# Step offsets of the differential-attention phase and of the transposes of its output, in the first block's slab schedule

A Trainium2 kernel in raw Bass, reviewed for correctness before it was run.

## The reference

~~~python
import math
import jax, jax.numpy as jnp
from jax import lax
import numpy as np
D_MODEL = 1024
BATCH = 1
SEQ = 256
DEPTH = 1
RET_HEADS = 8
RET_DK = 64
RET_DV = 128
RET_CHUNK = 128
DIFF_HEADS = 8
DIFF_DK = 64
DIFF_DV = 2 * DIFF_DK
Q_BLOCK = 128
EPS = 1e-6
RET_QK = RET_HEADS * RET_DK
RET_V = RET_HEADS * RET_DV
DIFF_QK = DIFF_HEADS * 2 * DIFF_DK
DIFF_V = DIFF_HEADS * DIFF_DV
IN_SPLITS = (RET_QK, RET_QK, RET_V, RET_V, DIFF_QK, DIFF_QK, DIFF_V, DIFF_V, D_MODEL, D_MODEL)
N_IN = 2 * RET_QK + 2 * RET_V + 2 * DIFF_QK + 2 * DIFF_V + 2 * D_MODEL
def rms_norm(x, g):
    xf = x.astype(jnp.float32)
    xf = xf * lax.rsqrt(jnp.mean(xf * xf, axis=-1, keepdims=True) + EPS)
    return xf * g.astype(jnp.float32)
def retention(q, k, v):
    B, S, H, dk = q.shape
    dv = v.shape[-1]
    C = RET_CHUNK
    n = S // C
    log_gamma = jnp.log1p(-jnp.exp2(-5.0 - jnp.arange(H, dtype=jnp.float32)))
    pos = jnp.arange(C, dtype=jnp.float32)
    rel = pos[:, None] - pos[None, :]
    inner_decay = jnp.where(rel >= 0, jnp.exp(jnp.maximum(rel, 0.0)[None] * log_gamma[:, None, None]), 0.0)
    q_decay = jnp.exp((pos + 1.0)[None] * log_gamma[:, None])
    k_decay = jnp.exp((C - 1.0 - pos)[None] * log_gamma[:, None])
    chunk_decay = jnp.exp(C * log_gamma)
    def to_chunks(t):
        return t.astype(jnp.float32).reshape(B, n, C, H, t.shape[-1]).transpose(1, 0, 3, 2, 4)
    qc = to_chunks(q)
    kc = to_chunks(k) * (dk ** -0.5)
    vc = to_chunks(v)
    def step(state, inp):
        qi, ki, vi = inp
        scores = jnp.einsum('bhnd,bhmd->bhnm', qi, ki) * inner_decay
        out = (jnp.einsum('bhnm,bhme->bhne', scores, vi)
               + jnp.einsum('bhnd,bhde->bhne', qi, state) * q_decay[..., None])
        state = (state * chunk_decay[:, None, None]
                 + jnp.einsum('bhmd,bhme->bhde', ki * k_decay[..., None], vi))
        return state, out
    state0 = jnp.zeros((B, H, dk, dv), jnp.float32)
    _, out = lax.scan(step, state0, (qc, kc, vc))
    return out.transpose(1, 0, 3, 2, 4).reshape(B, S, H, dv)
def diff_attention(q, k, v, lam):
    B, S, H, _, dk = q.shape
    slopes = jnp.exp2(-8.0 * jnp.arange(1, H + 1, dtype=jnp.float32) / H)
    q = q.astype(jnp.float32) * (dk ** -0.5)
    k = k.astype(jnp.float32)
    v = v.astype(jnp.float32)
    outs = []
    for i in range(S // Q_BLOCK):
        start, end = i * Q_BLOCK, (i + 1) * Q_BLOCK
        qb = q[:, start:end]
        kb = k[:, :end]
        vb = v[:, :end]
        dist = (jnp.arange(start, end)[:, None] - jnp.arange(end)[None, :]).astype(jnp.float32)
        s = jnp.einsum('bqhjd,bkhjd->bhjqk', qb, kb) - slopes[None, :, None, None, None] * dist
        s = jnp.where(dist >= 0, s, -jnp.inf)
        p = jax.nn.softmax(s, axis=-1)
        a = p[:, :, 0] - lam * p[:, :, 1]
        outs.append(jnp.einsum('bhqk,bkhe->bqhe', a, vb))
    return jnp.concatenate(outs, axis=1)
def first_inputs(seed: int = 0) -> dict:
    key = jax.random.key(seed)
    ks = jax.random.split(key, 15)
    f32 = jnp.float32
    n = lambda k, s: jax.random.normal(k, s, f32)
    return {
        "x": n(ks[0], (BATCH, SEQ, D_MODEL)),
        "norm_g": 1.0 + 0.02 * n(ks[1], (DEPTH, D_MODEL)),
        "w_in": n(ks[2], (DEPTH, D_MODEL, N_IN)) * D_MODEL ** -0.5,
        "ret_norm_g": 1.0 + 0.02 * n(ks[3], (DEPTH, RET_V)),
        "ret_w_o": n(ks[4], (DEPTH, RET_V, D_MODEL)) * RET_V ** -0.5,
        "diff_q_norm_g": 1.0 + 0.02 * n(ks[5], (DEPTH, DIFF_DK)),
        "diff_k_norm_g": 1.0 + 0.02 * n(ks[6], (DEPTH, DIFF_DK)),
        "diff_lq1": 0.1 * n(ks[7], (DEPTH, DIFF_DK)),
        "diff_lk1": 0.1 * n(ks[8], (DEPTH, DIFF_DK)),
        "diff_lq2": 0.1 * n(ks[9], (DEPTH, DIFF_DK)),
        "diff_lk2": 0.1 * n(ks[10], (DEPTH, DIFF_DK)),
        "diff_sub_norm_g": 1.0 + 0.02 * n(ks[11], (DEPTH, DIFF_V)),
        "diff_w_o": n(ks[12], (DEPTH, DIFF_V, D_MODEL)) * DIFF_V ** -0.5,
        "w_out": n(ks[13], (DEPTH, D_MODEL, D_MODEL)) * D_MODEL ** -0.5,
    }
def first_block(x, norm_g, w_in, ret_norm_g, ret_w_o, diff_q_norm_g, diff_k_norm_g,
              diff_lq1, diff_lk1, diff_lq2, diff_lk2, diff_sub_norm_g, diff_w_o, w_out):
    B, S, _ = x.shape
    split_idx = [int(v) for v in np.cumsum(IN_SPLITS)[:-1]]
    for l in range(DEPTH):
        h = rms_norm(x, norm_g[l]).astype(x.dtype)
        z = jnp.einsum('bsd,dn->bsn', h, w_in[l])
        (q_r, k_r, v_r, gate_r, q_d, k_d, v_d, gate_d,
         mg_r, mg_d) = jnp.split(z, split_idx, axis=-1)
        o_r = retention(q_r.reshape(B, S, RET_HEADS, RET_DK),
                        k_r.reshape(B, S, RET_HEADS, RET_DK),
                        v_r.reshape(B, S, RET_HEADS, RET_DV))
        o_r = rms_norm(o_r, ret_norm_g[l].reshape(RET_HEADS, RET_DV)).reshape(B, S, RET_V)
        o_r = (o_r * jax.nn.silu(gate_r.astype(jnp.float32))).astype(x.dtype)
        y_r = jnp.einsum('bse,ed->bsd', o_r, ret_w_o[l])
        lam_init = 0.8 - 0.6 * math.exp(-0.3 * l)
        lam = (jnp.exp(jnp.sum(diff_lq1[l].astype(jnp.float32) * diff_lk1[l].astype(jnp.float32)))
               - jnp.exp(jnp.sum(diff_lq2[l].astype(jnp.float32) * diff_lk2[l].astype(jnp.float32)))
               + lam_init)
        qd = rms_norm(q_d.reshape(B, S, DIFF_HEADS, 2, DIFF_DK), diff_q_norm_g[l])
        kd = rms_norm(k_d.reshape(B, S, DIFF_HEADS, 2, DIFF_DK), diff_k_norm_g[l])
        o_d = diff_attention(qd, kd, v_d.reshape(B, S, DIFF_HEADS, DIFF_DV), lam)
        o_d = rms_norm(o_d, diff_sub_norm_g[l].reshape(DIFF_HEADS, DIFF_DV)) * (1.0 - lam_init)
        o_d = (o_d.reshape(B, S, DIFF_V) * jax.nn.silu(gate_d.astype(jnp.float32))).astype(x.dtype)
        y_d = jnp.einsum('bse,ed->bsd', o_d, diff_w_o[l])
        m = jax.nn.sigmoid(mg_r) * y_r + jax.nn.sigmoid(mg_d) * y_d
        x = (x + jnp.einsum('bsd,de->bse', m, w_out[l])).astype(x.dtype)
    return x
DEPTH_2 = 2
N_A = DEPTH_2 // 2
N_B = DEPTH_2 - N_A
N_HEADS = 16
HEAD_DIM = D_MODEL // N_HEADS
D_FF = 2816
CONV_WIDTH = 31
RMS_EPS = 1e-6
LN_EPS = 1e-5
HALF_STEP = 0.5
def rms_norm_2(x, g):
    xf = x.astype(jnp.float32)
    y = xf * lax.rsqrt(jnp.mean(xf * xf, axis=-1, keepdims=True) + RMS_EPS)
    return (y * g.astype(jnp.float32)).astype(x.dtype)
def layer_norm(x, g, b):
    xf = x.astype(jnp.float32)
    mu = jnp.mean(xf, axis=-1, keepdims=True)
    xc = xf - mu
    var = jnp.mean(xc * xc, axis=-1, keepdims=True)
    y = xc * lax.rsqrt(var + LN_EPS) * g.astype(jnp.float32) + b.astype(jnp.float32)
    return y.astype(x.dtype)
def swiglu_ffn(x, w_gate, w_up, w_down):
    return (jax.nn.silu(x @ w_gate) * (x @ w_up)) @ w_down
def conformer_conv(x, w_pw1, b_pw1, w_dw, b_dw, ln_g, ln_b, w_pw2, b_pw2):
    h = x @ w_pw1 + b_pw1
    a, gate = jnp.split(h, 2, axis=-1)
    h = a * jax.nn.sigmoid(gate)
    h = lax.conv_general_dilated(
        h, w_dw[:, None, :].astype(h.dtype),
        window_strides=(1,), padding=[(CONV_WIDTH - 1, 0)],
        dimension_numbers=('NWC', 'WIO', 'NWC'),
        feature_group_count=D_MODEL) + b_dw
    h = jax.nn.silu(layer_norm(h, ln_g, ln_b))
    return h @ w_pw2 + b_pw2
def split_heads(t):
    b, s, _ = t.shape
    return t.reshape(b, s, N_HEADS, HEAD_DIM).transpose(0, 2, 1, 3)
def stick_breaking_attention(q, k, v):
    s_len = q.shape[2]
    scale = HEAD_DIM ** -0.5
    outs = []
    for blk in range(s_len // Q_BLOCK):
        start = blk * Q_BLOCK
        end = start + Q_BLOCK
        qb = q[:, :, start:end]
        kb = k[:, :, :end]
        vb = v[:, :, :end]
        z = jnp.einsum('bhqd,bhkd->bhqk', qb, kb, preferred_element_type=jnp.float32) * scale
        t_pos = jnp.arange(start, end)[:, None]
        s_pos = jnp.arange(end)[None, :]
        causal = s_pos < t_pos
        log_beta = jax.nn.log_sigmoid(z)
        log_one_minus = jnp.where(causal, jax.nn.log_sigmoid(-z), 0.0)
        log_remain = lax.cumsum(log_one_minus, axis=3, reverse=True) - log_one_minus
        weights = jnp.where(causal, jnp.exp(log_beta + log_remain), 0.0)
        outs.append(jnp.einsum('bhqk,bhkd->bhqd', weights.astype(vb.dtype), vb))
    return jnp.concatenate(outs, axis=2)
def second_inputs(seed: int = 0) -> dict:
    key = jax.random.key(seed)
    ks = jax.random.split(key, 32)
    f32 = jnp.float32
    def w(k, shape, fan_in):
        return jax.random.normal(k, shape, f32) * (fan_in ** -0.5)
    def gain(k, shape):
        return 1.0 + 0.02 * jax.random.normal(k, shape, f32)
    def bias(k, shape):
        return 0.01 * jax.random.normal(k, shape, f32)
    D, F = D_MODEL, D_FF
    return {
        "x": jax.random.normal(ks[0], (BATCH, SEQ, D), f32),
        "ffn1_norm": gain(ks[1], (DEPTH_2, D)),
        "ffn1_w_gate": w(ks[2], (DEPTH_2, D, F), D),
        "ffn1_w_up": w(ks[3], (DEPTH_2, D, F), D),
        "ffn1_w_down": w(ks[4], (DEPTH_2, F, D), F),
        "mix_norm": gain(ks[5], (DEPTH_2, D)),
        "ffn2_norm": gain(ks[6], (DEPTH_2, D)),
        "ffn2_w_gate": w(ks[7], (DEPTH_2, D, F), D),
        "ffn2_w_up": w(ks[8], (DEPTH_2, D, F), D),
        "ffn2_w_down": w(ks[9], (DEPTH_2, F, D), F),
        "conv_w_pw1": w(ks[10], (N_A, D, 2 * D), D),
        "conv_b_pw1": bias(ks[11], (N_A, 2 * D)),
        "conv_w_dw": w(ks[12], (N_A, CONV_WIDTH, D), CONV_WIDTH),
        "conv_b_dw": bias(ks[13], (N_A, D)),
        "conv_ln_g": gain(ks[14], (N_A, D)),
        "conv_ln_b": bias(ks[15], (N_A, D)),
        "conv_w_pw2": w(ks[16], (N_A, D, D), D),
        "conv_b_pw2": bias(ks[17], (N_A, D)),
        "kv_norm": gain(ks[18], (D,)),
        "w_kv": w(ks[19], (D, 2 * D), D),
        "attn_w_q": w(ks[20], (N_B, D, D), D),
        "attn_w_o": w(ks[21], (N_B, D, D), D),
        "final_norm": gain(ks[22], (D,)),
    }
def second_block(x, ffn1_norm, ffn1_w_gate, ffn1_w_up, ffn1_w_down, mix_norm,
              ffn2_norm, ffn2_w_gate, ffn2_w_up, ffn2_w_down,
              conv_w_pw1, conv_b_pw1, conv_w_dw, conv_b_dw, conv_ln_g, conv_ln_b,
              conv_w_pw2, conv_b_pw2, kv_norm, w_kv, attn_w_q, attn_w_o, final_norm):
    b, s, d = x.shape
    h = x
    k_shared = None
    v_shared = None
    for layer in range(DEPTH_2):
        h = h + HALF_STEP * swiglu_ffn(rms_norm_2(h, ffn1_norm[layer]),
                                       ffn1_w_gate[layer], ffn1_w_up[layer], ffn1_w_down[layer])
        u = rms_norm_2(h, mix_norm[layer])
        if layer < N_A:
            i = layer
            h = h + conformer_conv(u, conv_w_pw1[i], conv_b_pw1[i], conv_w_dw[i], conv_b_dw[i],
                                   conv_ln_g[i], conv_ln_b[i], conv_w_pw2[i], conv_b_pw2[i])
        else:
            i = layer - N_A
            q = split_heads(u @ attn_w_q[i])
            o = stick_breaking_attention(q, k_shared, v_shared)
            o = o.transpose(0, 2, 1, 3).reshape(b, s, d)
            h = h + o @ attn_w_o[i]
        h = h + HALF_STEP * swiglu_ffn(rms_norm_2(h, ffn2_norm[layer]),
                                       ffn2_w_gate[layer], ffn2_w_up[layer], ffn2_w_down[layer])
        if layer == N_A - 1:
            kv = rms_norm_2(h, kv_norm) @ w_kv
            k_flat, v_flat = jnp.split(kv, 2, axis=-1)
            k_shared = split_heads(k_flat)
            v_shared = split_heads(v_flat)
    return rms_norm_2(h, final_norm)
def setup_inputs(seed=0):
    out = dict(first_inputs(seed))
    for name, value in second_inputs(seed + 1).items():
        if name != "x":
            out[name + "_2"] = value
    return out
def reference(
    x, norm_g, w_in, ret_norm_g, ret_w_o, diff_q_norm_g, diff_k_norm_g, diff_lq1, diff_lk1,
    diff_lq2, diff_lk2, diff_sub_norm_g, diff_w_o, w_out, ffn1_norm_2, ffn1_w_gate_2,
    ffn1_w_up_2, ffn1_w_down_2, mix_norm_2, ffn2_norm_2, ffn2_w_gate_2, ffn2_w_up_2,
    ffn2_w_down_2, conv_w_pw1_2, conv_b_pw1_2, conv_w_dw_2, conv_b_dw_2, conv_ln_g_2,
    conv_ln_b_2, conv_w_pw2_2, conv_b_pw2_2, kv_norm_2, w_kv_2, attn_w_q_2, attn_w_o_2,
    final_norm_2,
):
    x = first_block(
        x, norm_g, w_in, ret_norm_g, ret_w_o, diff_q_norm_g, diff_k_norm_g, diff_lq1, diff_lk1,
        diff_lq2, diff_lk2, diff_sub_norm_g, diff_w_o, w_out,
    )
    return second_block(
        x, ffn1_norm_2, ffn1_w_gate_2, ffn1_w_up_2, ffn1_w_down_2, mix_norm_2, ffn2_norm_2,
        ffn2_w_gate_2, ffn2_w_up_2, ffn2_w_down_2, conv_w_pw1_2, conv_b_pw1_2, conv_w_dw_2,
        conv_b_dw_2, conv_ln_g_2, conv_ln_b_2, conv_w_pw2_2, conv_b_pw2_2, kv_norm_2, w_kv_2,
        attn_w_q_2, attn_w_o_2, final_norm_2,
    )
_drawn_inputs = setup_inputs
def setup_inputs(seed=0):
    import zlib
    import numpy as np
    out = dict(_drawn_inputs(seed))
    spreads = {}
    factors = {'ret_norm_g': 8.0,
     'diff_q_norm_g': 8.0,
     'diff_k_norm_g': 8.0,
     'diff_lq1': 200.0,
     'diff_lk1': 46.352,
     'diff_lq2': 8.0,
     'diff_lk2': 8.0,
     'diff_sub_norm_g': 8.0,
     'ffn1_norm_2': 5.305,
     'mix_norm_2': 4.666,
     'ffn2_norm_2': 6.256,
     'conv_b_pw1_2': 32.222,
     'conv_b_dw_2': 22.959,
     'conv_ln_g_2': 19.764,
     'conv_ln_b_2': 39.9,
     'conv_b_pw2_2': 28.198,
     'kv_norm_2': 18.5,
     'final_norm_2': 25.778}
    for name, (base, spread) in spreads.items():
        noise = np.random.default_rng([zlib.crc32(name.encode()), seed]).standard_normal(out[name].shape)
        drawn = base * np.exp(spread * noise) if base else spread * noise
        out[name] = __import__('jax').numpy.asarray(drawn.astype(out[name].dtype))
    for name, factor in factors.items():
        out[name] = (out[name] * factor).astype(out[name].dtype)
    return out
~~~

## The kernel before

This version passed the check below.

Parts that the change does not touch are left out, as marked.

~~~python
import math
from contextlib import ExitStack
import numpy as np
import concourse.bass as bass
from concourse import mybir
F32 = mybir.dt.float32
F32R = mybir.dt.float32r
ACT = mybir.ActivationFunctionType
ALU = mybir.AluOpType
AX = mybir.AxisListType
P = 128
T = 256
TT = T // P
D = 1024
KT = D // P
CW = 512
SLOTS = 4
AHEAD = 2
SLAB_K = 4
F = 2816
FW = CW // 2
FC = F // FW
FT = F // P
DOWN_SLABS = 2 * FT // SLAB_K
FFN_SLABS = 2 * FC + DOWN_SLABS
EPS, LN_EPS = 1e-6, 1e-5
TAPS = 31
RH, RDK, RDV = 8, 64, 128
DH, DDK = 8, 64
SH, SDK = 16, 64
SP = 3
CLAMP = 40.0
LOG_GAMMA = [math.log1p(-2.0 ** (-5 - i)) for i in range(RH)]
KV_ORDER = [(c + 2 * i, half) for i in range(2) for half in range(2) for c in range(2)]
LAM_INIT = 0.8 - 0.6
FIRST_CHUNKS = 24
QR, KR, VR, QD, KD, VD, GR, MR, GD, MD, WR, WD, WO = 0, 1, 2, 4, 6, 8, 10, 12, 14, 16, 18, 20, 22
W_IN_COLS = ([0, 512, 1024, 1536] + [3072, 3584, 4096, 4608, 5120, 5632] + [2048, 2560]
# ... lines 39 to 53 left out
PLACE, SLABS = places()
HIST = TAPS - 1
WINDOW = P + HIST
SPEC_A = P
SPEC_B = 3 * (WINDOW // 2 - 1) + 2 - SPEC_A
SPEC_COLS = 2 * P
# ... lines 60 to 69 left out
        table[:, r] = analyse(k, part, own)
        table[P - HIST:, SPEC_COLS + r] = analyse(k, part, np.arange(HIST))
        for q in range(4):
            table[32 * q:32 * q + TAPS, 2 * SPEC_COLS + r] = analyse(k, part, HIST - np.arange(TAPS))
        angle = 2 * np.pi * ((k * own) % WINDOW) / WINDOW
        co, si = np.cos(angle) / WINDOW, np.sin(angle) / WINDOW
        back = co if k in (0, WINDOW // 2) else 2 * {"re": co + si, "im": si - co, "sum": -si}[part]
        half, row = divmod(r, P)
        table[row, 3 * SPEC_COLS + half * P:3 * SPEC_COLS + (half + 1) * P] = back
    table[SPEC_B, 3 * SPEC_COLS + P:] = 1.0
    return table.astype(np.float32)
GAINS = ["norm_g", "ret_norm_g", "diff_sub_norm_g", "ffn1a", "ffn1b", "mixa", "mixb", "ffn2a", "ffn2b", "kv",
         "ln_g", "ln_b"]
GROW = {n: i * KT for i, n in enumerate(GAINS)}
NG = len(GAINS) * KT
RS_X, RS_F1A, RS_MIXA, RS_F2A, RS_KV, RS_MIXB, RS_F2B, RS_OUT = range(8)
def pair_order(n):
    order = [(0, 0), (1, 0), (0, 1), (1, 1)]
    for c in range(2, n):
        order += [(c, 0), (c, 1)]
    return order
def plain_order(n):
    return [(c, h) for c in range(n) for h in range(2)]
def build(nc, A, out):
    with ExitStack() as ctx:
        def sb(name, shape, dt=F32, to=ctx):
            return to.enter_context(nc.sbuf_tensor(name, shape, dt))
        def sem(name):
            return ctx.enter_context(nc.semaphore(name))
        raw = sb("raw", [P, SLOTS, SLAB_K * CW])
        whi = sb("whi", [P, SLOTS, SLAB_K * CW], F32R)
        wlo = sb("wlo", [P, SLOTS, SLAB_K * CW], F32R)
        h = sb("h", [P, TT, D])
        aT = sb("aT", [P, KT, 2, T], F32R)
        aT_hi, aT_lo = aT[:, :, 0, :], aT[:, :, 1, :]
        ident = sb("ident", [P, P])
        gain = sb("gain", [P, NG])
        mhalf = sb("mhalf", [P, 32])
        stats = sb("stats", [P, TT, 2, 6])
        rs = sb("rs", [P, 8, TT])
        rs_tmp = sb("rs_tmp", [P, 8, TT])
        rs_down = sb("rs_down", [P, 8, TT])
        rs_half = sb("rs_half", [P, TT])
        mv = sb("mv", [P, TT, 2])
        msq = sb("msq", [P, TT])
        dqk_g = sb("dqk_g", [P, 2])
        dqk_s = sb("dqk_s", [P, 2])
        sb("align", [P, 112])
        first = ExitStack()
        rowbuf = sb("rowbuf", [P, TT, D], to=first)
        rowbuf2 = sb("rowbuf2", [P, TT, D], to=first)
        qkT_d = sb("qkT_d", [P, 2 * DH, T], to=first)
        qk_r = sb("qk_r", [P, TT, D], to=first)
        v_r = sb("v_r", [P, TT, D], to=first)
        qkT_r = sb("qkT_r", [P, KT, T], to=first)
        bT_hi = sb("bT_hi", [P, KT, T], F32R, to=first)
        bT_lo = sb("bT_lo", [P, KT, T], F32R, to=first)
        prob = sb("prob", [P, 2, 3 * P], to=first)
        attw = sb("attw", [P, 3 * P], to=first)
        gain_rows = attw[:, 0:P]
        attT = sb("attT", [P, 2, 3 * P], to=first)
        rel = sb("rel", [P, T], to=first)
        headbias = sb("headbias", [P, 2, T], to=first)
        ss_r = sb("ss_r", [P, TT, RH], to=first)
        c_r = sb("c_r", [P, TT, RH], to=first)
        ss_d = sb("ss_d", [P, TT, DH], to=first)
        c_d = sb("c_d", [P, TT, DH], to=first)
        ss_qk = sb("ss_qk", [P, TT, 4, 8], to=first)
        r_qk = sb("r_qk", [P, TT, 4, 8], to=first)
        lvec = v_r[:, 0, 0:4 * DDK].rearrange("p (a d) -> p a d", d=DDK)
        lprod = sb("lprod", [P, DDK], to=first)
        lsum = sb("lsum", [P, 2], to=first)
        lpair = sb("lpair", [P, 2], to=first)
        lexp = sb("lexp", [P, 2], to=first)
        neglam = sb("neglam", [P, 1], to=first)
        mx = sb("mx", [P, 2, 4], to=first)
        nmx = sb("nmx", [P, 2, 4], to=first)
        psums = sb("psums", [P, 2, 4], to=first)
        rsums = sb("rsums", [P, 2, 4], to=first)
        squares = sb("squares", [P, CW], to=first)
        tanhs = squares
        gated = prob[:, :, :].rearrange("p a n -> p (a n)")[:, 0:CW]
        first.close()
        second = ExitStack()
        act_out = sb("act_out", [P, 2, FW // P, T], to=second)
        hid = sb("hid", [P, 2, FW // P, T], to=second)
        ones = sb("ones", [P, P], to=second)
        rdiag = sb("rdiag", [P, TT, P], to=second)
        rsb = sb("rsb", [P, T], to=second)
        hT_hi = sb("hT_hi", [P, FT, T], F32R, to=second)
        hT_lo = sb("hT_lo", [P, FT, T], F32R, to=second)
        kT = sb("kT", [P, KT, T], to=second)
        vS = sb("vS", [P, TT, D], to=second)
        g_out = sb("g_out", [P, D], to=second)
        low_part = sb("low_part", [P, 2, FW // P, T], to=second)
        second.close()
        conv = ExitStack()
        sb("conv_from", [P, 2 * 2 * TT * FW + P + TT * P + T], to=conv)
        u = sb("u", [P, TT, D], to=conv)
        spec = sb("spec", [P, 2, TT, D], to=conv)
        tap_spec = sb("tap_spec", [P, 2, D], to=conv)
        yn = sb("yn", [P, TT, D], to=conv)
        pre = sb("pre", [P, 2, TT, CW], to=conv)
        yT = pre[:, :, :, :].rearrange("p a b n -> p (a b n)").rearrange("p (k n) -> p k n", n=T)
        pbias = sb("pbias", [P, 4, CW], to=conv)
        b2 = sb("b2", [P, D], to=conv)
        table = sb("table", [P, 4 * SPEC_COLS], to=conv)
        taps = sb("taps", [P, D // 4], to=conv)
        ystat = sb("ystat", [P, TT, 2, 6], to=conv)
        ymv = sb("ymv", [P, TT, 2], to=conv)
        ydev = sb("ydev", [P, TT], to=conv)
        yrs = sb("yrs", [P, TT], to=conv)
        ln_eps = sb("ln_eps", [P, 1], to=conv)
        own_tokens = table[:, 0:SPEC_COLS]
        last_tokens = table[:, SPEC_COLS:2 * SPEC_COLS]
        of_taps = table[:, 2 * SPEC_COLS:3 * SPEC_COLS]
        back = table[:, 3 * SPEC_COLS:4 * SPEC_COLS]
        spectrum = nc.inline_tensor(spectrum_table(), name="spectrum").ap()
        conv.close()
        stick = ExitStack()
        sb("stick_from", [P, 2 * 2 * TT * FW + P + TT * P + T], to=stick)
        qT = sb("qT", [P, KT, T], to=stick)
        sp_raw = sb("sp_raw", [P, SP, 2, 3 * P], to=stick)
        sp = sb("sp", [P, SP, 2, 3 * P], to=stick)
        wexp = sb("wexp", [P, SP, 2, 3 * P], to=stick)
        cmask = sb("cmask", [P, 3 * P], to=stick)
        ntri = sb("ntri", [P, P], to=stick)
        nones = sb("nones", [P, P], to=stick)
        stick.close()
        acc_pair = [ctx.enter_context(nc.psum_tensor(f"acc{p}", [P, TT, CW], F32)) for p in range(2)]
        acc = [[pair[:, t, :] for t in range(TT)] for pair in acc_pair]
        tp_pair = ctx.enter_context(nc.psum_tensor("tp", [P, 2, CW], F32))
        tp = [tp_pair[:, i, :] for i in range(2)]
        att_pair = ctx.enter_context(nc.psum_tensor("att", [P, 2, CW], F32))
        att = [att_pair[:, i, :] for i in range(2)]
        spair = [att_pair, acc_pair[1], tp_pair]
        landed = [sem(f"slab_landed{i}") for i in range(SLOTS)]
        hi_ready = sem("hi_ready")
        lo_ready = sem("lo_ready")
        half_done = sem("half_done")
        acc_free = sem("acc_free")
        act_read = sem("act_read")
        rdiag_ready = sem("rms_diagonal_ready"); rsb_mm = sem("rms_spread"); rsb_ready = sem("rms_rows_ready")
        gate_ready = sem("gate_scaled"); low_copied = sem("low_products_copied"); rs_down_ready = sem("rs_halved")
        silu_made = sem("silu_made"); hid_ready = sem("hidden_ready")
        hid_hi = sem("hidden_high"); hid_lo = sem("hidden_low")
        tp_ready = sem("tp_ready")
        tp_hi = sem("tp_hi")
        tp_lo = sem("tp_lo")
        norm_g_landed = sem("norm_g_landed")
        gains_landed = sem("other_gains_landed")
        small_landed = sem("small_vectors_landed")
        x_landed = sem("x_landed")
        x_again = sem("x_again")
        conv_dma = sem("conv_dma")
        taps_landed = sem("taps_landed")
        gout_landed = sem("gout_landed")
        pool_ready = sem("pool_ready")
        gain_t = sem("gain_transposed")
        gain_ready = sem("gain_ready")
        stat_ready = sem("stat_ready")
        pool_step = sem("pool_step")
        dve_step = sem("dve_step")
        act_step = sem("act_step")
        rs_ready = sem("rs_ready")
        lexp_ready = sem("lexp_ready")
        lsum_ready = sem("lsum_ready")
        rt_fill = sem("ret_transposed"); rt_done = sem("ret_qk_copied")
        rb_ready = sem("decay_ready"); r_score = sem("ret_scored"); r_prob = sem("ret_decayed")
        r_out = sem("ret_multiplied"); r_done = sem("ret_read")
        cr_ready = sem("ret_scales_ready")
        qk_ss = sem("qk_summed"); qk_rs = sem("qk_scales_ready")
        dt_fill = sem("diff_transposed"); dt_done = sem("diff_qk_copied")
        db_ready = sem("alibi_ready"); d_score = sem("diff_scored"); d_max = sem("diff_maxed")
        d_exp = sem("diff_exped"); d_comb = sem("diff_combined"); d_tr = sem("diff_weights_transposed")
        d_trc = sem("diff_weights_copied"); d_out = sem("diff_multiplied"); d_done = sem("diff_read")
        cd_ready = sem("diff_scales_ready")
        od_ready = sem("diff_gated")
        glu_sig = sem("glu_sigmoided"); glu_done = sem("glu_multiplied")
        pad_ready = sem("constants_set")
        tap_mm = sem("taps_analysed"); tap_done = sem("tap_spectrum_copied")
        fwd_mm = sem("tokens_analysed"); prod_done = sem("spectra_multiplied"); inv_mm = sem("tokens_made_again")
        dev_ready = sem("deviation_ready"); yrs_ready = sem("inverse_deviation_ready"); ystat_ready = sem("conv_variance_ready")
        normed = sem("normed"); yn_tr = sem("normed_transposed"); siluc = sem("conv_silu")
        silh = sem("conv_high"); silo = sem("conv_split")
        pw2_early = sem("pw2_first_tokens"); pw2_left = sem("pw2_left_columns")
        s_score = sem("stick_scored"); s_min = sem("stick_clamped"); s_ln = sem("stick_ln")
        s_sp = sem("stick_softplus"); s_spm = sem("stick_masked"); s_cum = sem("stick_cumulated")
        s_exp = sem("stick_exped"); s_arg = sem("stick_log_weights"); s_pv = sem("stick_multiplied")
        s_hi = sem("stick_out_high"); s_lo = sem("stick_out_low")
        out_ready = sem("out_ready")
        out_landed = sem("out_landed")
        def ffn_pair(name, c, up):
            g = PLACE[name].g
            ring = [acc_pair[(g + 1) % 2], att_pair, acc_pair[g % 2]]
            return ring[(2 * (c - 1) + up) % 3]
        GAIN_STEP = 8
        LAM_STEP = 4
        RET0 = 9
        DTR0 = 18
        DIF0 = 22
        ORT = 34
        ODT = 36
        p1, p2a, pkv, pq, po = PLACE["pw1"], PLACE["pw2"], PLACE["kv"], PLACE["q"], PLACE["o"]
        FFNS = [("ffn1a", RS_F1A), ("ffn2a", RS_F2A), ("ffn1b", RS_KV), ("ffn2b", RS_F2B)]
        act_base, n = {}, 0
        for c in list(range(QD, QD + 4)) + list(range(GR, GR + 8)):
            act_base[c] = n
            n += 2
        SPREADS = ["ffn1a", "ffn2a", "kv", "q", "ffn2b"]
        def y_banks(t):
            return acc[(PLACE["pw1"].g + 1 + t) % 2]
        pw2_banks = [att, acc[(PLACE["pw1"].g + 1) % 2]]
        FFN_AT = {name: i for i, (name, _) in enumerate(FFNS)}
        block = ctx.enter_context(nc.Block())
        @block.sync
        def _(sp_):
            for t in range(TT):
                sp_.dma_start(h[:, t, :], A["x"][0, t * P:(t + 1) * P, :]).then_inc(x_landed, 16)
            def load(k, top, bottom, halves=2):
                if k >= SLOTS:
                    sp_.wait_ge(lo_ready, k - SLOTS + 1)
                for q, src in enumerate((top, bottom)):
                    dst = raw[:, k % SLOTS, :].rearrange("p (k n) -> p k n", n=CW)
                    dst = dst[:, 2 * q:2 * q + 2, :] if halves == 2 else dst[:, :, q * FW:(q + 1) * FW]
                    sp_.dma_start(dst, src).then_inc(landed[k % SLOTS], 16)
            def rows(w, kt, nkt, col, width=CW):
                return w[kt * P:(kt + nkt) * P, col].rearrange("(k p) n -> p k n", p=P)
            def square(k0, w, order):
                for s, (col, half) in enumerate(order):
                    cols = slice(col, col + CW)
                    load(k0 + s, rows(w, 4 * half, 2, cols), rows(w, 4 * half + 2, 2, cols))
            def gated_pair(k, wg, wu, col, half):
                load(k, rows(wg, 4 * half, 4, col), rows(wu, 4 * half, 4, col), halves=1)
            def ffn(name, wg, wu, wd):
                k0 = PLACE[name].k
                for s, (c, half) in enumerate(pair_order(FC)):
                    gated_pair(k0 + s, wg, wu, slice(c * FW, (c + 1) * FW), half)
                for s in range(DOWN_SLABS):
                    parts = []
                    for q in (2 * s, 2 * s + 1):
                        n, pair = divmod(q, FT // 2)
                        parts.append(rows(wd, 2 * pair, 2, slice(n * CW, (n + 1) * CW)))
                    load(k0 + 2 * FC + s, *parts)
            w_in = A["w_in"][0]
            start = pair_order(18)
            square(0, w_in, [(W_IN_COLS[c], half) for c, half in start[:4]])
            square(4, w_in, [(W_IN_COLS[c], half) for c, half in start[4:]])
            order2 = plain_order(2)
            square(2 * WR, A["ret_w_o"][0], [(c * CW, half) for c, half in order2])
            square(2 * WD, A["diff_w_o"][0], [(c * CW, half) for c, half in order2])
            square(2 * WO, A["w_out"][0], [(c * CW, half) for c, half in order2])
            def ffn_named(name, which, layer):
                ffn(name, A[f"{which}_w_gate_2"][layer], A[f"{which}_w_up_2"][layer], A[f"{which}_w_down_2"][layer])
            ffn_named("ffn1a", "ffn1", 0)
            pw1 = A["conv_w_pw1_2"][0]
            for s, (c, half) in enumerate(pair_order(4)):
                load(p1.k + s, rows(pw1, 4 * half, 4, slice(c * FW, (c + 1) * FW)),
                     rows(pw1, 4 * half, 4, slice(D + c * FW, D + (c + 1) * FW)), halves=1)
            square(p2a.k, A["conv_w_pw2_2"][0], [(c * CW, half) for c, half in pair_order(2)])
            ffn_named("ffn2a", "ffn2", 0)
            square(pkv.k, A["w_kv_2"], [(c * CW, half) for c, half in KV_ORDER])
            ffn_named("ffn1b", "ffn1", 1)
            square(pq.k, A["attn_w_q_2"][0], [(c * CW, half) for c, half in pair_order(2)])
            square(po.k, A["attn_w_o_2"][0], [(c * CW, half) for c, half in pair_order(2)])
            ffn_named("ffn2b", "ffn2", 1)
            for t in range(TT):
                for n in range(2):
                    cols = slice(n * CW, (n + 1) * CW)
                    sp_.wait_ge(out_ready, 2 * t + n + 1)
                    sp_.dma_start(out[0, t * P:(t + 1) * P, cols], h[:, t, cols]).then_inc(out_landed, 16)
            sp_.wait_ge(out_landed, 16 * 2 * TT)
        @block.gpsimd
        def _(pool):
            steps = [0]
            def own(ins):
                steps[0] += 1
                ins.then_inc(pool_step, 1)
                pool.wait_ge(pool_step, steps[0])
            own(nc.gpsimd.memset(ident[:, :], 0.0))
            nc.gpsimd.affine_select(out=ident[:, :], in_=ident[:, :], compare_op=ALU.not_equal, fill=1.0,
                                    base=0, pattern=[[-1, P]], channel_multiplier=1).then_inc(pool_ready, 1)
            own(nc.gpsimd.memset(mhalf[:, :], -0.5))
            own(nc.gpsimd.iota(rel[:, :], pattern=[[1, T]], base=0, channel_multiplier=-1,
                               allow_small_or_imprecise_dtypes=True))
            nc.gpsimd.affine_select(out=rel[:, :], in_=rel[:, :], compare_op=ALU.is_ge, fill=1e9,
                                    base=0, pattern=[[1, T]], channel_multiplier=-1).then_inc(pool_ready, 1)
            def rsqrt(dst, src, tmp, scale, eps, done):
                own(nc.gpsimd.tensor_scalar(tmp, src, scale, eps, ALU.mult, ALU.add))
                e = mhalf[:, 0:math.prod(dst.shape[1:])]
                if len(dst.shape) == 3:
                    e = e.rearrange("p (a b) -> p a b", b=dst.shape[2])
                nc.gpsimd.tensor_tensor(dst, tmp, e, ALU.pow).then_inc(done, 1)
            def residual_rs(use):
                pool.wait_ge(stat_ready, use + 1)
                rsqrt(rs[:, use, :], rs_tmp[:, use, :], rs_tmp[:, use, :], 1.0, EPS, rs_ready)
                pool.wait_ge(rs_ready, use + 1)
                nc.gpsimd.tensor_scalar(rs_down[:, use, :], rs[:, use, :], 0.5, None, ALU.mult)\
                    .then_inc(rs_down_ready, 1)
            residual_rs(RS_X)
            pool.wait_ge(rs_ready, 1)
            own(nc.gpsimd.tensor_scalar(rs_half[:, :], rs[:, RS_X, :], 0.5, None, ALU.mult))
            for i, v in enumerate((A["diff_q_norm_g"][0], A["diff_k_norm_g"][0])):
                for j in range(2):
                    pool.dma_start(dqk_g[j * DDK:(j + 1) * DDK, i:i + 1],
                                   v.rearrange("(p a) -> p a", a=1)).then_inc(small_landed, 16)
            for i, name in enumerate(("diff_lq1", "diff_lk1", "diff_lq2", "diff_lk2")):
                pool.dma_start(lvec[:, i, :], A[name][0:1, :].to_broadcast([P, DDK])).then_inc(small_landed, 16)
            one = {"ret_norm_g": A["ret_norm_g"][0],
                   "diff_sub_norm_g": A["diff_sub_norm_g"][0],
                   "ffn1a": A["ffn1_norm_2"][0], "ffn1b": A["ffn1_norm_2"][1], "mixa": A["mix_norm_2"][0],
                   "mixb": A["mix_norm_2"][1], "ffn2a": A["ffn2_norm_2"][0], "ffn2b": A["ffn2_norm_2"][1],
                   "kv": A["kv_norm_2"]}
            one |= {"ln_g": A["conv_ln_g_2"][0], "ln_b": A["conv_ln_b_2"][0]}
            for name in GAINS[1:]:
                pool.dma_start(gain_rows[GROW[name]:GROW[name] + KT, :],
                              one[name].rearrange("(k p) -> k p", p=P)).then_inc(gains_landed, 16)
            for c in range(4):
                for t in range(TT):
                    pool.wait_ge(qk_ss, 2 * c + t + 1)
                    rsqrt(r_qk[:, t, c, :], ss_qk[:, t, c, :], ss_qk[:, t, c, :], 1.0 / DDK, EPS, qk_rs)
                if c == 3:
                    pool.wait_ge(r_done, RH)
                    rsqrt(c_r[:, :, :], ss_r[:, :, :], ss_r[:, :, :], 1.0 / RDV, EPS, pool_step)
                    steps[0] += 1
                    pool.wait_ge(pool_step, steps[0])
                    for t in range(TT):
                        nc.gpsimd.tensor_scalar(c_r[:, t, :], c_r[:, t, :], rs_half[:, t:t + 1], None,
                                                ALU.mult).then_inc(cr_ready, 1)
            pool.wait_ge(rb_ready, RH)
            own(nc.gpsimd.iota(rel[:, :], pattern=[[1, T]], base=-P, channel_multiplier=-1,
                               allow_small_or_imprecise_dtypes=True))
            own(nc.gpsimd.affine_select(out=rel[:, :], in_=rel[:, :], compare_op=ALU.is_ge, fill=-1e34,
                                        base=P, pattern=[[-1, T]], channel_multiplier=1))
            for i in range(DH):
                if i >= 2:
                    pool.wait_ge(d_max, i - 1)
                else:
                    pool.wait_ge(r_prob, RH)
                nc.gpsimd.tensor_scalar(headbias[:, i % 2, :], rel[:, :], 2.0 ** (-8.0 * (i + 1) / DH), None,
                                        ALU.mult).then_inc(db_ready, 1)
            pool.wait_ge(d_done, DH)
            rsqrt(c_d[:, :, :], ss_d[:, :, :], ss_d[:, :, :], 1.0 / (2 * DDK), EPS, pool_step)
            steps[0] += 1
            pool.wait_ge(pool_step, steps[0])
            for t in range(TT):
                nc.gpsimd.tensor_scalar(c_d[:, t, :], c_d[:, t, :], rs_half[:, t:t + 1], 1.0 - LAM_INIT,
                                        ALU.mult, ALU.mult).then_inc(cd_ready, 1)
            pool.wait_ge(tp_ready, 16)
            for t in range(TT):
                pool.dma_start(h[:, t, :], A["x"][0, t * P:(t + 1) * P, :]).then_inc(x_again, 16)
            residual_rs(RS_F1A)
            nc.gpsimd.memset(ones[:, :], 1.0).then_inc(pool_ready, 1)
            pool.wait_ge(half_done, 2 * p1.k)
            pool.dma_start(pbias[:, :, 0:FW], A["conv_b_pw1_2"][0:1, 0:D].rearrange("a (c n) -> a c n", n=FW)
                           .to_broadcast([P, 4, FW])).then_inc(conv_dma, 16)
            pool.dma_start(pbias[:, :, FW:CW], A["conv_b_pw1_2"][0:1, D:2 * D].rearrange("a (c n) -> a c n", n=FW)
                           .to_broadcast([P, 4, FW])).then_inc(conv_dma, 16)
            pool.dma_start(table[:, :], spectrum).then_inc(taps_landed, 16)
            for q in range(4):
                pool.dma_start(taps[32 * q:32 * q + TAPS, :], A["conv_w_dw_2"][0][:, q * (D // 4):(q + 1) * (D // 4)])\
                    .then_inc(taps_landed, 16)
            pool.dma_start(b2[:, :], A["conv_b_pw2_2"][0:1, :].to_broadcast([P, D])).then_inc(conv_dma, 16)
            for t in range(TT):
                pool.dma_start(spec[SPEC_B:SPEC_B + 1, 1, t, :], A["conv_b_dw_2"][0:1, :]).then_inc(taps_landed, 16)
            nc.gpsimd.memset(ln_eps[:, :], LN_EPS).then_inc(pad_ready, 1)
            residual_rs(RS_MIXA)
            pool.wait_ge(ystat_ready, 2)
            own(nc.gpsimd.tensor_scalar(ydev[:, 1:2], ymv[:, 1, 1:2], 1.0, LN_EPS, ALU.mult, ALU.add))
            nc.gpsimd.tensor_tensor(yrs[:, 1:2], ydev[:, 1:2], mhalf[:, 0:1], ALU.pow).then_inc(yrs_ready, 1)
            residual_rs(RS_F2A)
            residual_rs(RS_KV)
            residual_rs(RS_MIXB)
            pool.wait_ge(half_done, 2 * pq.k)
            own(nc.gpsimd.memset(ntri[:, :], -1.0))
            nc.gpsimd.affine_select(out=ntri[:, :], in_=ntri[:, :], compare_op=ALU.is_ge, fill=0.0,
                                    base=0, pattern=[[-1, P]], channel_multiplier=1).then_inc(pad_ready, 1)
            def causal(dst, src, fill):
                pick = lambda v: v.rearrange("p (a n) -> p a n", n=P)[:, 0:3:2, :]
                return nc.gpsimd.affine_select(out=pick(dst), in_=pick(src), compare_op=ALU.is_gt, fill=fill,
                                               base=0, pattern=[[0, 2], [1, P]], channel_multiplier=-1)
            own(nc.gpsimd.memset(cmask[:, :], 0.0))
            own(causal(cmask[:, :], cmask[:, :], -1e30))
            nc.gpsimd.memset(nones[:, :], -1.0).then_inc(pad_ready, 1)
            for i in range(SH // 2):
                pool.wait_ge(s_sp, i + 1)
                for e in range(2):
                    causal(sp[:, i % SP, e, :], sp[:, i % SP, e, :], 0.0).then_inc(s_spm, 1)
            residual_rs(RS_F2B)
            pool.dma_start(g_out[:, :], A["final_norm_2"].rearrange("(a n) -> a n", a=1)
                           .to_broadcast([P, D])).then_inc(gout_landed, 16)
            for t in range(TT):
                pool.wait_ge(stat_ready, RS_OUT + t + 1)
                tile = rs_tmp[:, RS_OUT, t:t + 1]
                rsqrt(rs[:, RS_OUT, t:t + 1], tile, tile, 1.0, EPS, rs_ready)
        @block.tensor
        def _(pe):
            mm_ = nc.tensor.matmul
            def natural(Tx, kt, t):
                return Tx[:, kt, t * P:(t + 1) * P]
            def part(banks, Th, Tl, slot, pos, kts, t, first_, last_, tokens=natural, split=None):
                for j, kt in enumerate(kts):
                    if split and t == 0:
# ... lines 473 to 615 left out
            for s, (c, half) in enumerate(first_order):
# ... lines 617 to 660 left out
                if DTR0 <= s < DTR0 + 4:
                    for e in range(2):
# ... lines 663 to 674 left out
                        last.then_inc(dt_fill, 1)
                if DIF0 <= s < DIF0 + DH:
                    i = s - DIF0
                    if i == 0:
                        pe.wait_ge(dt_done, 8)
                    else:
                        pe.wait_ge(d_max, i)
                    for j in range(2):
# ... lines 683 to 685 left out
                        mm_(att[j][:, P:3 * P], qh[:, P:T], kh[:, :], start=True, stop=True).then_inc(d_score, 1)
                if DIF0 < s <= DIF0 + DH:
                    i = s - DIF0 - 1
                    pe.wait_ge(d_comb, i + 1)
                    if i >= 1:
# ... lines 691 to 696 left out
                    last.then_inc(d_tr, 1)
                if DIF0 + 1 < s <= DIF0 + DH + 1:
                    i = s - DIF0 - 2
                    pe.wait_ge(d_trc, i + 1)
                    if i == 0:
# ... lines 702 to 708 left out
                if ORT <= s < ORT + 2:
# ... lines 710 to 712 left out
                    for e in range(2):
                        q = 2 * (s - ORT) + e
                        fill(4 + q, of(h), (2 * q, 2 * q + 1))
                if ODT <= s < ODT + 2:
                    pe.wait_ge(od_ready, TT)
                    for e in range(2):
                        q = 2 * (s - ODT) + e
                        fill(8 + q, of(rowbuf), (2 * q, 2 * q + 1))
                if s == 2 * WO - 2:
# ... lines 722 to 895 left out
        def _(act):
            A_ = nc.scalar.activation
# ... lines 898 to 927 left out
            for s in range(2 * FIRST_CHUNKS):
# ... lines 929 to 963 left out
                if DTR0 < s <= DTR0 + 4:
                    for e in range(2):
                        i = 2 * (s - DTR0 - 1) + e
                        act.wait_ge(dt_fill, i + 1)
                        A_(qkT_d[:, 2 * i:2 * i + 2, :], att[i % 2][:, :].rearrange("p (k n) -> p k n", n=T), ACT.Copy,
                           scale=dqk_s[:, i // 4:i // 4 + 1]).then_inc(dt_done, 1)
                if DIF0 + 1 < s <= DIF0 + DH + 1:
                    i = s - DIF0 - 2
                    act.wait_ge(d_tr, i + 1)
                    if i >= 2:
                        act.wait_ge(d_out, i - 1)
                    A_(attT[:, i % 2, :], tp[0][:, 0:3 * P], ACT.Copy).then_inc(d_trc, 1)
                if ORT < s <= ORT + 2:
                    act.wait_ge(gain_ready, 2)
                    for e in range(2):
                        q = 2 * (s - ORT - 1) + e
                        fill_hi(4 + q, bT_hi, (2 * q, 2 * q + 1), "ret_norm_g")
                if ODT < s <= ODT + 2:
                    for e in range(2):
                        q = 2 * (s - ODT - 1) + e
                        fill_hi(8 + q, aT_hi, (2 * q, 2 * q + 1), "diff_sub_norm_g")
                if s in (2 * WO - 1, 2 * WO):
# ... lines 986 to 992 left out
                if s == LAM_STEP:
                    act.wait_ge(lsum_ready, 1)
                    A_(lexp[:, :], lpair[:, :], ACT.Exp).then_inc(lexp_ready, 1)
                if DIF0 < s <= DIF0 + DH:
                    i = s - DIF0 - 1
                    act.wait_ge(d_max, i + 1)
                    for j in range(2):
# ... lines 1000 to 1004 left out
                    last.then_inc(d_exp, 1)
                if DIF0 + 2 < s <= DIF0 + DH + 2:
                    i = s - DIF0 - 3
                    act.wait_ge(d_out, i + 1)
                    A_(rowbuf[:, :, i * P:(i + 1) * P], tp[1][:, 0:T].rearrange("p (t n) -> p t n", n=P), ACT.Copy)
# ... lines 1010 to 1133 left out
        def _(dve):
            V = nc.vector
# ... lines 1136 to 1203 left out
            for s in range(2 * FIRST_CHUNKS):
# ... lines 1205 to 1217 left out
                for c in range(GR, GR + 8):
                    if s == 2 * c + 2:
                        cols = slice((c % 2) * CW, (c % 2 + 1) * CW)
                        for t in range(TT):
                            dve.wait_ge(act_read, act_base[c] + t + 1)
                            if c in (MR, MR + 1, MD, MD + 1):
# ... lines 1224 to 1226 left out
                                continue
                            if c < MR and s > DIF0 + 1:
                                dve.wait_ge(d_comb, s - DIF0 - 1)
                            dst = gated if c < MR else v_r[:, t, cols]
                            V.scalar_tensor_tensor(dst, tanhs[:, :], 1.0, acc[c % 2][t][:, :], ALU.add, ALU.mult)\
# ... lines 1232 to 1240 left out
                if RET0 < s <= RET0 + RH:
# ... lines 1242 to 1248 left out
                    V.scalar_tensor_tensor(attT[:, i % 2, T:3 * P], att[i % 2][:, T:3 * P], RDK ** -0.5,
                                           headbias[:, i % 2, 0:P], ALU.mult, ALU.mult).then_inc(r_prob, 1)
                if DIF0 < s <= DIF0 + DH:
                    i = s - DIF0 - 1
                    dve.wait_ge(d_score, 2 * i + 2)
                    dve.wait_ge(db_ready, i + 1)
# ... lines 1255 to 1265 left out
                if ORT < s <= ORT + 2:
                    dve.wait_ge(gain_ready, 2)
                    for e in range(2):
                        q = 2 * (s - ORT - 1) + e
                        fill_lo(4 + q, bT_hi, bT_lo, (2 * q, 2 * q + 1), "ret_norm_g")
                if ODT < s <= ODT + 2:
                    for e in range(2):
                        q = 2 * (s - ODT - 1) + e
                        fill_lo(8 + q, aT_hi, aT_lo, (2 * q, 2 * q + 1), "diff_sub_norm_g")
                for c in range(WR, WR + 4):
# ... lines 1276 to 1315 left out
                for c in range(QD, QD + 4):
                    if s == 2 * c + 2:
                        dst = rowbuf if c < KD else rowbuf2
                        for t in range(TT):
                            dve.wait_ge(qk_rs, 2 * (c - QD) + t + 1)
                            V.scalar_tensor_tensor(heads8(dst[:, t, (c % 2) * CW:(c % 2 + 1) * CW]),
                                                   heads8(acc[c % 2][t][:, :]), rs[:, RS_X, t:t + 1],
                                                   r_qk[:, t, c - QD, :].unsqueeze(2).to_broadcast([P, 8, DDK]),
                                                   ALU.mult, ALU.mult).then_inc(acc_free, 1)
                if DIF0 < s <= DIF0 + DH:
                    i = s - DIF0 - 1
                    dve.wait_ge(d_exp, i + 1)
                    step(V.reciprocal(rsums[:, i % 2, :], psums[:, i % 2, :]))
# ... lines 1329 to 1342 left out
                    last.then_inc(d_comb, 1)
                if DIF0 + DH + 4 <= s < DIF0 + DH + 4 + TT:
                    t = s - (DIF0 + DH + 4)
                    dve.wait_ge(cd_ready, TT)
                    for i in range(DH):
# ... lines 1348 to 1648 left out
_INS = ["x", "norm_g", "w_in", "ret_norm_g", "ret_w_o", "diff_q_norm_g", "diff_k_norm_g", "diff_lq1", "diff_lk1",
# ... lines 1650 to 1654 left out
def kernel(**inputs):
# ... lines 1656 to 1661 left out
    for name in _INS:
        a = _np.ascontiguousarray(inputs[name])
        arrays[f"in_{name}_dram"] = a
        aps[name] = nc.dram_tensor(f"in_{name}_dram", a.shape, _mybir.dt.from_np(a.dtype), kind="ExternalInput").ap()
    y = nc.dram_tensor("out_0_dram", (1, T, D), _mybir.dt.float32, kind="ExternalOutput").ap()
# ... lines 1667 to 1670 left out
~~~

## The change

The first block runs its attention work between the weight-slab matmuls, at steps named by constants. The change starts the eight differential-attention heads two slab steps later, at step 24 instead of 22. The transposes of their gated output move by the same two steps, to 38 and 39, just ahead of the `diff_w_o` slabs at step 40. This leaves more slack after the q/k transposes.

~~~diff
--- before.py
+++ after.py
@@ -266,11 +266,11 @@
         GAIN_STEP = 8
         LAM_STEP = 4
         RET0 = 9
         DTR0 = 18
-        DIF0 = 22
+        DIF0 = 24
         ORT = 34
-        ODT = 36
+        ODT = 38
         p1, p2a, pkv, pq, po = PLACE["pw1"], PLACE["pw2"], PLACE["kv"], PLACE["q"], PLACE["o"]
         FFNS = [("ffn1a", RS_F1A), ("ffn2a", RS_F2A), ("ffn1b", RS_KV), ("ffn2b", RS_F2B)]
         act_base, n = {}, 0
         for c in list(range(QD, QD + 4)) + list(range(GR, GR + 8)):
~~~

## The check

The check is the build for the chip, then a run in the instruction-level simulator with its race detector on. The run must end, and the outputs must be finite and agree with the reference within bounds. The ways it can end:

A. it passes
B. a data race: two accesses to the same memory (SBUF, PSUM or DRAM) that nothing orders, a PSUM bank conflict among them
C. a semaphore race: a wait that different increments can meet, or an increment or clear that is not ordered with a wait and can change what the wait sees
D. deadlock or hang: instructions wait on each other for ever, whether the build finds the cycle, the simulator stops, or the run times out
E. NaN or inf turns up in an output or on the way
F. wrong values: finite, but they differ from the reference by more than the check allows
G. a read of memory that was never written or still holds another tile's data, or an access out of bounds
H. the build refuses the kernel: no space, an operand or instruction that the hardware rules do not allow, or a check of the builder such as low-precision accumulation
I. the chip stops the program with an error

## The review, before the run

Only `DIF0` and `ODT` change. No shape, dtype or formula changes, so the risk lies in the phases that did not move: the gates (DVE steps 22 to 36), `ORT` (34, 35), WR (slabs 36 to 39) and WD (slabs 40 to 43).

**New timetable.**
- PE scores heads at 24..31, transposes weights at 25..32 and multiplies by V at 26..33.
- DVE takes maxima and combines at 25..32.
- ACT copies `tp[1]` to `rowbuf` at 27..34.
- DVE gates the output at 36 and 37.
- PE transposes it at 38 and 39; ACT and DVE split it at 39 and 40.

**`tp` banks at step 34 (least trusted).** Head 7's product goes into `tp[1]` at PE step 33, and ACT reads it near the end of its step 34. PE's `ORT` fills 4 and 5 also start at step 34, presumably into the two `tp` banks. Before, the read fell in step 32, two steps clear. The new order needs a wait on `d_done` (8) at `ORT`, or an equivalent, and the three lines there are not shown. If the old order came only from ACT's earlier step through the weight-split semaphores, this is now a PSUM race. Every neighbouring handoff carries its own semaphore, so an explicit wait is likely.

With that wait no cycle forms. ACT step 34 needs `d_out` 8 from PE step 33 and the tanh handshake for chunk 16, whose matmuls end at step 33. Nothing visible there needs a later PE step.

**`gated` aliases `prob`.** It is written at DVE steps 22 and 24. The guard `if c < MR and s > DIF0 + 1` no longer fires, since 24 is not above 25. No wait is needed: the first `prob` write by ACT is at step 25, after `act.wait_ge(d_max, i + 1)`. DVE raises that `d_max` after its step-24 gate work.

**`tanhs` aliases `squares`.** If ACT uses `squares` as scratch for head sums, the last collision moves from chunk 15 at step 32 to chunk 16 at step 34. Parity is unchanged, and neither step has an exp section to order it. The old version already needed a real wait there.

**Merge gates MD (DVE steps 34, 36).** Their destination is not shown. Suppose it reuses the storage of `v_d`. Step 34 would overwrite columns of heads 0..3, last read at PE step 29. Step 36 would overwrite heads 4..7, after ACT waited for `d_out` 8 in step 34. Both are safe. `qkT_d` is last read at PE step 31, also safe.

**`v_r`.** The GD gates land at 30 and 32, before the output gating at 36. The diff heads do not appear to read `v_r`.

**`rowbuf`.** Head copies end at ACT step 34. Pool waits `d_done` 8, computes `c_d` and raises `cd_ready`, and DVE waits for `TT` of those at 36. PE then waits `od_ready` at 38. A write of the WR product into `rowbuf` at DVE step 38 would now be a hazard, because fills 8 and 9 are split only at step 39. An in-place product in the gate buffer is more natural.

**`aT` for WD.** Fills 8..11 finish in ACT and DVE step 40, the step in which PE starts to need them. `ORT` has the same relation to WR (34, 35, splits at 35 and 36, use at 36), so a wait of that kind works already. DVE step 40 performs `fill_lo` before its WR section, and that section needs only PE step 39, so there is no deadlock. `aT` is last read for `w_in` at PE step 35, before fill 8.

**Counts.** `d_score`, `d_max`, `d_exp`, `d_comb`, `d_tr`, `d_trc`, `d_out` and `d_done` use head indices, so the shift keeps their totals. `tp_ready` keeps order 4..7, 8..11, 12..15, and the last fills start at step 42. Pool's `headbias` waits use head counts, not steps.

**Numerics, space, uninitialised reads.** The same operations run on the same data. All phases end before step 48, and `PLACE` is untouched.

Chances: A 0.79, B 0.12, C 0.01, D 0.04, E 0.01, F 0.02, G 0.01, H 0.00, I 0.00.

Forecast: A

## The result

The version passed the check. It also gave the right result on a Trainium2 chip.

## An earlier try

An earlier version of this change deadlocked:

~~~text
DeadlockException: Deadlock detected!
simulate(): machine quiescent with 21 timeline(s) still parked — deadlock:
  core 0 I-10213: parked on SemWait { wait: SyncWait { sync_type: semaphore, id: 120, ant_name: Some("tp_hi"), wait_mode: sem_ge_imm, wait_value: Some(9), wait_reg: None }, receive_overhead_ns: 7 }
  core 0 I-10214: parked on DeviceAcquire { device: Engine { engine: DVE, component: WAIT_STAGE }, role: OTHER, parts: DeviceParts { mask: 65535, mode: 0 } }
  core 0 I-10216: parked on DeviceAcquire { device: Engine { engine: DVE, component: WAIT_STAGE }, role: OTHER, parts: DeviceParts { mask: 65535, mode: 0 } }
  core 0 I-10217: parked on DeviceAcquire { device: Engine { engine: DVE, component: WAIT_STAGE }, role: OTHER, parts: DeviceParts { mask: 65535, mode: 0 } }
  core 0 I-10219: parked on DeviceAcquire { device: Engine { engine: DVE, component: WAIT_STAGE }, role: OTHER, parts: DeviceParts { mask: 65535, mode: 0 } }
  core 0 I-10221: parked on DeviceAcquire { device: Engine { engine: DVE, component: WAIT_STAGE }, role: OTHER, parts: DeviceParts { mask: 65535, mode: 0 } }
[cut]
~~~

From that version to this one:

~~~diff
--- before.py
+++ after.py
@@ -263,19 +263,19 @@
             g = PLACE[name].g
             ring = [acc_pair[(g + 1) % 2], att_pair, acc_pair[g % 2]]
             return ring[(2 * (c - 1) + up) % 3]
         GAIN_STEP = 8
         LAM_STEP = 4
         RET0 = 9
         DTR0 = 18
         DIF0 = 24
         ORT = 34
-        ODT = 36
+        ODT = 38
         p1, p2a, pkv, pq, po = PLACE["pw1"], PLACE["pw2"], PLACE["kv"], PLACE["q"], PLACE["o"]
         FFNS = [("ffn1a", RS_F1A), ("ffn2a", RS_F2A), ("ffn1b", RS_KV), ("ffn2b", RS_F2B)]
         act_base, n = {}, 0
         for c in list(range(QD, QD + 4)) + list(range(GR, GR + 8)):
             act_base[c] = n
             n += 2
         SPREADS = ["ffn1a", "ffn2a", "kv", "q", "ffn2b"]
         def y_banks(t):
             return acc[(PLACE["pw1"].g + 1 + t) % 2]
~~~

## Why

The risky part of this change is the order of two sections inside one DVE step. The earlier try had the same new `DIF0 = 24` with the old `ODT = 36`, and it deadlocked. Moving `ODT` to 38 was the only difference to this passing version, so the runs pin the cause to that constant.

**Order in the code.** In each DVE step the section `if ODT < s <= ODT + 2:`, which calls `fill_lo(8 + q, ...)`, stands above `if DIF0 + DH + 4 <= s < DIF0 + DH + 4 + TT:`. The second section handles one token tile `t` per step. Most of its body is left out, but it follows `dve.wait_ge(cd_ready, TT)`. It is the evident place where the gated output is made and `od_ready` ("diff_gated") is raised, once per tile.

**The earlier try in numbers.**
- The output section ran at DVE steps 24+8+4 = 36 (t = 0) and 37 (t = 1).
- The first `fill_lo(8 + q, ...)` also ran at DVE step 37, above the t = 1 section.
- PE at its step 36 executes `pe.wait_ge(od_ready, TT)`, which needs both tiles, before fill 8.

DVE step 37 therefore waits first for the high part of fill 8. ACT makes that part in `fill_hi(8 + q, ...)` at its step 37, after PE's fill 8. PE's fill 8 waits for `od_ready` 2. The second increment belongs to the t = 1 section, which comes later in DVE's own code than the wait DVE is standing in. The waiter is above the holder on the same in-order engine, so the cycle closes.

The tool text agrees. I-10213 is parked on `tp_hi` at 9. Fills 0 to 7 account for eight, counting one increment per fill, so the ninth is fill 8. The other printed instructions are parked on DVE's `WAIT_STAGE`, as expected if they queue behind that wait.

**This version.** The output section still runs at DVE steps 36 and 37. PE waits for `od_ready` at step 38, and the `fill_lo` calls run at steps 39 and 40. Both increments stand earlier in DVE's code than the first wait for fill 8. The version before the change had the same order: output at 34 and 35, PE's wait at 36, splits from 37.

**Lower bound on the gap.** The last output step is `DIF0 + DH + 3 + TT`, here 37, and the first split is `ODT + 1`. By this argument `ODT` must be at least 37; the value 37 was not run. There is also a later edge, because the `diff_w_o` slabs begin at step 2 * `WD` = 40. With `ODT` = 38 the last splits are in step 40. A larger `ODT` was not run.

**`prob` and `gated`.** They share storage, and the guard `if c < MR and s > DIF0 + 1` no longer fires, since the gates run at steps 22 and 24. ACT's first exp section is at step 25, after `act.wait_ge(d_max, i + 1)`. DVE reaches its first maxima at step 25, after both gates. Raising `DIF0` keeps this order; the lines that read `gated` are left out.

**Head counts.** `d_score`, `d_max`, `d_exp`, `d_comb`, `d_tr`, `d_trc` and `d_out` are waited on by head index, so a shift by two steps changes no total.

**Not settled.** ACT's read of `tp[1]` for the last head now falls in step 34, the step in which `ORT` transposes begin on PE. The ordering lines are left out. The pass with the race detector on shows that no race was found there, but not which wait provides the order. The bodies of `fill`, `fill_hi` and `fill_lo` and the line that raises `od_ready` are also left out.

## On a chip

This version also gave the right result on a Trainium2 chip, but whether other runs, with other timing between the engines, would agree is open; nothing shown covers more than that result. One hazard to look for in any such kernel is a Vector instruction reading stale what the Vector instruction just before it wrote (nothing shown says whether the race detector reports it), which the Trainium skill's page "VectorE: DVE Perf Modes" reports as measured on trn2 when no semaphore stands between them.

## The review in hindsight

The forecast was right. The step that decided it was the timetable, with the note on `rowbuf`: "DVE gates the output at 36 and 37" and "PE then waits `od_ready` at 38". Those two lines put both increments ahead of the wait and ahead of the splits at 39 and 40.

There is one gap, which does not touch the timetable of this version. The review checked the order of sections within a DVE step only for step 40 ("DVE step 40 performs `fill_lo` before its WR section"). It did not apply that check to `fill_lo` against the output section, the pair that closed the cycle in the earlier try. It therefore never derived how small `ODT` may be for a given `DIF0`, and so did not show that moving `ODT` was necessary. Placing `if ODT < s <= ODT + 2:` above `if DIF0 + DH + 4 <= s` in DVE's code gives that bound by reading.

The place named as least trusted, the `tp` banks at step 34, rests on lines that are left out. The run found no race there, and the review's handling of it as a conditional was fair. The guard on `gated` was worked through correctly.

## What to carry to other kernels

When a phase in a step-scheduled kernel is moved, list the phases that consume its result and compute each one's earliest step from the new constants. If producer and consumer sections share an engine, compare their order inside a single step too: a wait placed above the section that feeds it, through other engines, deadlocks when both land in the same step. Here moving `DIF0` alone deadlocked, and moving `ODT` by the same two steps restored the order.
